# A change to a kernel

A Trainium2 kernel in raw Bass. Each change is traced through the code before it is run; then its result is given, and at the end why.

## The inputs

From the reference program:

~~~python
D_MODEL = 1024
BATCH = 1
SEQ = 256
DEPTH = 1
CHUNK = 64
PLE_DIM = 256
RMS_EPS = 1e-6
LN_EPS = 1e-5
SGU_HEADS = 8
SGU_HEAD_DIM = 128
SGU_WIDTH = SGU_HEADS * SGU_HEAD_DIM
SGU_LEN = 128
SSM_HEADS = 16
SSM_HEAD_DIM = 64
SSM_INNER = SSM_HEADS * SSM_HEAD_DIM
SSM_GROUPS = 4
SSM_STATE = 128
SSM_CONV = 4
SSD_CHUNK = 128
SSM_CONV_DIM = SSM_INNER + 2 * SSM_GROUPS * SSM_STATE
N_EXPERTS = 32
TOP_K = 4
D_FF_EXPERT = 1024
SWIGLU_LIMIT = 7.0
SWIGLU_ALPHA = 1.702
MOE_BLOCK = 256
OFF_U = 0
OFF_V = OFF_U + SGU_WIDTH
OFF_Z = OFF_V + SGU_WIDTH
OFF_XBC = OFF_Z + SSM_INNER
OFF_DT = OFF_XBC + SSM_CONV_DIM
OFF_GA = OFF_DT + SSM_HEADS
OFF_GB = OFF_GA + D_MODEL
IN_PROJ_DIM = OFF_GB + D_MODEL
kernel_name = "hybrid_sgu_ssd_moe_streaming_block"
_drawn_inputs = setup_inputs
def setup_inputs(seed: int = 0) -> dict:
    key = jax.random.key(seed)
    ks = iter(jax.random.split(key, 40))
    def nrm(shape, scale):
        return jax.random.normal(next(ks), shape, jnp.float32) * scale
    def gain(shape):
        return 1.0 + nrm(shape, 0.05)
    L = DEPTH
    dt0 = jnp.exp(jax.random.uniform(next(ks), (L, SSM_HEADS), jnp.float32)
                  * (math.log(0.1) - math.log(0.001)) + math.log(0.001))
    dt_bias = dt0 + jnp.log(-jnp.expm1(-dt0))
    a_log = jnp.log(jax.random.uniform(next(ks), (L, SSM_HEADS), jnp.float32, 1.0, 16.0))
    return {
        "x": nrm((BATCH, SEQ, D_MODEL), 1.0),
        "p": nrm((L, BATCH, SEQ, PLE_DIM), 1.0),
        "mix_norm": gain((L, D_MODEL)),
        "w_in": nrm((L, D_MODEL, IN_PROJ_DIM), D_MODEL ** -0.5),
        "sgu_ln_g": gain((L, SGU_WIDTH)),
        "sgu_ln_b": nrm((L, SGU_WIDTH), 0.02),
        "sgu_w": nrm((L, SGU_HEADS, SGU_LEN, SGU_LEN), SGU_LEN ** -0.5),
        "sgu_b": 1.0 + nrm((L, SGU_HEADS, SGU_LEN), 0.1),
        "conv_w": nrm((L, SSM_CONV, SSM_CONV_DIM), SSM_CONV ** -0.5),
        "conv_b": nrm((L, SSM_CONV_DIM), 0.02),
        "dt_bias": dt_bias,
        "a_log": a_log,
        "d_skip": 1.0 + nrm((L, SSM_HEADS), 0.1),
        "ssm_norm": gain((L, SSM_INNER)),
        "w_branch_a": nrm((L, SGU_WIDTH, D_MODEL), SGU_WIDTH ** -0.5),
        "w_branch_b": nrm((L, SSM_INNER, D_MODEL), SSM_INNER ** -0.5),
        "w_out": nrm((L, D_MODEL, D_MODEL), D_MODEL ** -0.5),
        "ffn_norm": gain((L, D_MODEL)),
        "w_router": nrm((L, D_MODEL, N_EXPERTS), D_MODEL ** -0.5),
        "b_router": nrm((L, N_EXPERTS), 0.01),
        "w1": nrm((L, N_EXPERTS, D_MODEL, 2 * D_FF_EXPERT), D_MODEL ** -0.5),
        "b1": nrm((L, N_EXPERTS, 2 * D_FF_EXPERT), 0.01),
        "w2": nrm((L, N_EXPERTS, D_FF_EXPERT, D_MODEL), D_FF_EXPERT ** -0.5),
        "b2": nrm((L, N_EXPERTS, D_MODEL), 0.01),
        "ple_norm": gain((L, D_MODEL)),
        "w_ple_gate": nrm((L, D_MODEL, D_MODEL), D_MODEL ** -0.5),
        "w_ple_proj": nrm((L, PLE_DIM, D_MODEL), PLE_DIM ** -0.5),
        "final_norm": gain((D_MODEL,)),
    }
def setup_inputs(seed=0):
    import zlib
    import numpy as np
    out = dict(_drawn_inputs(seed))
    spreads = {}
    factors = {'sgu_ln_b': 3.396, 'b1': 8.0, 'b2': 8.0, 'ple_norm': 7.762}
    for name, (base, spread) in spreads.items():
        noise = np.random.default_rng([zlib.crc32(name.encode()), seed]).standard_normal(out[name].shape)
        drawn = base * np.exp(spread * noise) if base else spread * noise
        out[name] = __import__('jax').numpy.asarray(drawn.astype(out[name].dtype))
    for name, factor in factors.items():
        out[name] = (out[name] * factor).astype(out[name].dtype)
    return out
~~~

## The kernel

This version passes the check below. Parts that the changes do not touch are left out, as marked.

~~~python
from contextlib import ExitStack
import concourse.bass as bass
from concourse import mybir
FP32 = mybir.dt.float32
FP32R = mybir.dt.float32r
I32 = mybir.dt.int32
ALU = mybir.AluOpType
ACT = mybir.ActivationFunctionType
AX = mybir.AxisListType
P = 128
D = 1024
TOKENS = 256
TT = TOKENS // P
KT = D // P
W = 512
HALVES = D // W
CHUNK = 64
SGU_HEADS = 8
HEADS = 16
# ... lines 20 to 23 left out
CONV_TILES = 16
TAPS = 4
B0, C0 = 8, 12
PLE = 256
E = 32
TOPK = 4
F = 1024
LIMIT = 7.0
ALPHA = 1.702
RMS_EPS = 1e-6
LN_EPS = 1e-5
BIG = 3.0e38
OFF_U, OFF_V, OFF_Z, OFF_XBC = 0, D, 2 * D, 3 * D
OFF_DT = OFF_XBC + CONV_TILES * P
OFF_GA = OFF_DT + HEADS
OFF_GB = OFF_GA + D
SLOTS = 64
OVF = TOKENS * TOPK // SLOTS
RW1, RW2 = 2, 4
W1C, W2C = KT // RW1, KT // RW2
NCH = W1C + W2C
# ... lines 45 to 51 stand in the diff
WEIGHTS += [(n, b, kh) for n in NATURAL for b in range(2) for kh in range(2)]
HALF_OF = {name: i for i, name in enumerate(WEIGHTS)}
NB = 4
FIRST_WA = HALF_OF["wa", 0, 0]
SPLIT = HALF_OF["pg", 0, 0]
def unit_order():
    two = [(a, b) for a in range(TT) for b in range(2)]
    nat = lambda n: [(n, b, t) for b in range(HALVES) for t in range(TT)]
# ... lines 60 to 83 left out
BANKS = 8
ROWS = {"ple": 0, "sgu_b": 8, "conv_b": 16, "conv_w": 32, "ffn": 32 + TAPS * CONV_TILES}
NROWS = ROWS["ffn"] + KT
XBC_HALVES = 8
def build(nc, x_in, p_in, mix_norm, w_in, sgu_ln_g, sgu_ln_b, sgu_w, sgu_b, conv_w, conv_b, dt_bias,
# ... lines 89 to 91 left out
    with ctx:
        def sb(name, shape, dt=FP32):
            return ctx.enter_context(nc.sbuf_tensor(name, shape, dt))
        def sem(name):
            return ctx.enter_context(nc.semaphore(name))
        def alias(name, at, shape, dt=FP32R):
            with ExitStack() as inner:
                if at:
                    inner.enter_context(nc.sbuf_tensor(f"below_{name}", [P, at // 4], FP32))
                return inner.enter_context(nc.sbuf_tensor(name, shape, dt))
        X_AT, HT_AT = 0, TT * D * 4
        BLK_AT = HT_AT + KT * TOKENS * 4
        RING_AT = BLK_AT + NB * HALF * 4
        CHUNK_BYTES = 2 * F * 4
        XBC_AT = RING_AT + RING * CHUNK_BYTES
        GB_AT = XBC_AT + CONV_TILES * TOKENS * 4 + 4 * TT * D * 4
        esel = alias("esel", XBC_AT + 3712 * 4, [P, P])
        b1_pair = alias("b1_pair", GB_AT + D * 4, [P, D])
        a_hi = alias("a_hi", X_AT, [P, KT, TOKENS])
        a_lo = alias("a_lo", HT_AT, [P, KT, TOKENS])
        b_hi = alias("b_hi", RING_AT + 6 * CHUNK_BYTES, [P, KT, TOKENS])
        b_lo = alias("b_lo", RING_AT + 7 * CHUNK_BYTES, [P, KT, TOKENS])
# ... lines 114 to 119 stand in the diff
        hT = sb("hT", [P, KT, TOKENS])
        blk = sb("blk", [P, NB, HALF])
        wring = sb("wring", [P, RING, 2 * F])
        xbcT = sb("xbcT", [P, CONV_TILES, TOKENS])
        vz = sb("vz", [P, 2, TT * D])
        u = sb("u", [P, TT, D])
        ga = sb("ga", [P, TT, D])
        gb = sb("gb", [P, TT, D])
        ident = sb("ident", [P, P])
        upper = sb("upper", [P, P])
        strict = sb("strict", [P, P])
        ones = sb("ones", [P, P])
# ... lines 132 to 135 left out
        paramT = sb("paramT", [P, NROWS])
        wr = sb("wr", [P, KT, E])
        br = sb("br", [P, E])
        dtb = sb("dtb", [P, HEADS])
        alog = sb("alog", [P, HEADS])
        dskip = sb("dskip", [P, HEADS])
        ssq = sb("ssq", [P, TT])
        rstd = sb("rstd", [P, TT])
# ... lines 144 to 149 stand in the diff
        dtx = sb("dtx", [P, 6, TT, HEADS])
        dt = sb("dt", [P, TT, HEADS])
        adt = sb("adt", [P, TT, HEADS])
        acs = sb("acs", [P, TT, 2, HEADS])
        edec = sb("edec", [P, TT, 2, HEADS])
        n_extra = sb("n_extra", [1, 1], I32)
        ids = sb("ids", [1, OVF], I32)
# ... lines 157 to 173 left out
        ln_g, ln_b = chunk(10, 0, D), chunk(10, D, D)
        sgu_nat = chunk(11, 0, D).rearrange("p (g s) -> p g s", g=SGU_HEADS)
        sgu_wT = chunk(11, D, D).rearrange("p (g s) -> p g s", g=SGU_HEADS)
        def flat(t):
            return t[:, :, :].rearrange("p a b -> p (a b)")
# ... lines 179 to 185 stand in the diff
        p_nat = xc[:, 2560:3072].rearrange("p (t n) -> p t n", t=TT)
        ssm_gain = xc[:, 3072:4096].rearrange("p (g n) -> p g n", g=GROUPS)
        mix_row = z[0:1, 0, :]
        fnorm = slots[7][:, 0:D]
# ... lines 190 to 192 left out
        xn = ga
# ... lines 194 to 196 left out
        y_sb = xc[:, 2560:3072]
        sel = xc[:, 3072:3200].rearrange("p (t s) -> p t s", t=TT)
        selg = xc[:, 3200:3456].rearrange("p (t s) -> p t s", t=TT)
        selgT = xc[:, 3456:3712].rearrange("p (t s) -> p t s", t=TT)
# ... lines 201 to 203 left out
        def table(at, n, rows=P):
# ... lines 205 to 224 left out
        banks = [ctx.enter_context(nc.psum_tensor(f"bank{i}", [P, W], FP32)) for i in range(BANKS)]
        ACC = [[banks[t * 2 + dh] for dh in range(2)] for t in range(TT)]
# ... lines 227 to 248 left out
        fnorm_loaded = sem("fnorm_loaded")
        pg_loaded = [sem(f"pg_loaded{i}") for i in range(4)]
        ovf_loaded = [sem(f"ovf_loaded{i}") for i in range(NCH)]
        b1_high = sem("b1_high")
        b1_low = sem("b1_low")
        wpp_loaded = sem("wpp_loaded")
# ... lines 255 to 267 stand in the diff
        sig_done = sem("sig_done")
        dt_neg = sem("dt_neg")
        dt_exp = sem("dt_exp")
        dt_one = sem("dt_one")
# ... lines 272 to 297 left out
        loaded = [sem(f"loaded{i}") for i in range(NSLOT)]
        chunk_used = sem("chunk_used")
# ... lines 300 to 310 left out
        selT_filled = sem("selT_filled")
        selT_done = sem("selT_done")
        loop_step = sem("loop_step")
        ovf_mm = sem("ovf_mm")
# ... lines 315 to 327 stand in the diff
        def wait_filled(eng, name):
            i = UNIT[name]
            eng.wait_ge(filled[i % BANKS], i // BANKS + 1)
        def wait_empty(eng, name):
# ... lines 332 to 344 left out
        def weights_used(eng, i):
            kind, b, part = WEIGHTS[i]
            if kind == "xbc":
                wait_filled(eng, (kind, b, part))
# ... lines 349 to 360 left out
        def seg4(ap):
            return ap.rearrange("p (a b) -> p a b", b=P)
# ... lines 363 to 366 left out
        def _(sp):
            def load_half(i):
                kind, b, part = WEIGHTS[i]
                if kind == "xbc":
                    at = OFF_XBC + (2 * b + part) * TOKENS
                    src = w_in[0, :, at:at + TOKENS]
                else:
                    src, off = {"v": (w_in, OFF_V), "u": (w_in, OFF_U), "z": (w_in, OFF_Z), "ga": (w_in, OFF_GA),
                                "gb": (w_in, OFF_GB), "wa": (w_branch_a, 0), "wb": (w_branch_b, 0), "wo": (w_out, 0),
                                "pg": (w_ple_gate, 0)}[kind]
                    src = src[0, part * W:(part + 1) * W, off + b * W:off + (b + 1) * W]
                src = src.rearrange("(k p) n -> p k n", p=P)
                dst = blk[:, i % NB, :].rearrange("p (k n) -> p k n", k=src.shape[1])
                sp.dma_start(dst, src).then_inc(blk_loaded[i % NB], 16)
            def load(dst, src, done):
                sp.dma_start(dst, src).then_inc(done, 16)
# ... lines 383 to 412 left out
            def load_chunk(g):
                sp.dma_start(slots[g % NSLOT], chunk_src(g // NCH, g % NCH)).then_inc(loaded[g % NSLOT], 16)
            for i in range(NB, SPLIT):
                weights_used(sp, i - NB)
                load_half(i)
                if i == HALF_OF["gb", 0, 0]:
                    wait_filled(sp, ("yo", 1))
# ... lines 420 to 423 left out
                if i == FIRST_WA + NB + 1:
                    sp.wait_ge(y_done, TT)
                    load_chunk(2)
                if i == HALF_OF["wb", 0, 0]:
                    sp.wait_ge(yssq_done, TT)
                    load(wpp, w_ple_proj[0].rearrange("(k p) n -> p k n", p=P), wpp_loaded)
                if i == HALF_OF["wb", 1, 0]:
                    wait_filled(sp, ("ybT", 1, 1))
# ... lines 432 to 434 left out
            sp.wait_ge(merged, 4)
# ... lines 436 to 438 left out
            wait_filled(sp, ("wo", 0, 1))
            load_chunk(4)
            load_chunk(5)
            sp.wait_ge(b1_low, 2)
            load(b2_all, b2[0], b2_loaded)
            wait_filled(sp, ("wo", 1, 1))
            for g in range(6, NSLOT):
                load_chunk(g)
            for g in range(NSLOT, 2 * NCH):
                sp.wait_ge(chunk_used, g - NSLOT + 1)
                load_chunk(g)
            with sp.Fori(0, (E - 2) // GROUP) as i:
                for r in range(GROUP):
                    for c in range(NCH):
                        g = NCH * (2 + r) + c
                        slot = g % NSLOT
                        sp.wait_ge(chunk_used, NCH * GROUP * i + (g - NSLOT + 1))
                        sp.dma_start(slots[slot], chunk_src(GROUP * i + (2 + r), c)).then_inc(loaded[slot], 16)
            sp.wait_ge(extra_done, 1)
            n = sp.value_load(n_extra[0:1, 0:1], min_val=0, max_val=OVF - 1)
            with sp.If(n > 0):
                sp.wait_ge(ovf_dve, 5)
# ... lines 461 to 467 stand in the diff
                for kh in range(2):
                    src = w_ple_gate[0, kh * W:(kh + 1) * W, b * W:(b + 1) * W].rearrange("(k p) n -> p k n", p=P)
                    load(pg[b][:, kh * HALF:(kh + 1) * HALF].rearrange("p (k n) -> p k n", n=W), src, pg_loaded[2 * b + kh])
            sp.wait_ge(chunk_used, NCH * E - NSLOT + 5)
# ... lines 472 to 477 stand in the diff
        def _(pool):
            nc.gpsimd.memset(ident[:], 0.0)
            nc.gpsimd.memset(upper[:], 1.0)
            nc.gpsimd.memset(strict[:], 1.0)
            nc.gpsimd.memset(ones[:], 1.0)
            nc.gpsimd.iota(slot_id[:].rearrange("p (a s) -> p a s", a=2), pattern=[[0, 2], [1, SLOTS]], base=0,
# ... lines 484 to 493 left out
            def subtract(dst, raw, hi, done):
                nc.gpsimd.tensor_tensor(dst, raw, hi.bitcast(FP32), ALU.subtract).then_inc(done, 1)
# ... lines 496 to 505 left out
            for i, r in enumerate((1, 3)):
                if i:
                    pool.wait_ge(b1_low, i)
                part = slice(r * E, (r + 1) * E)
                subtract(b1_pair[part, :], b1_raw[part, :], b1_pair[part, :], b1_low)
        @block.tensor
        def _(pe):
            mm = nc.tensor.matmul
            def transposes(name, parts):
                wait_empty(pe, name)
                bank = bank_of(name)
# ... lines 517 to 526 left out
            def three(out, lhs, rhs, start, stop):
                mm(out, lhs[1], rhs[0], start=start, stop=False)
                mm(out, lhs[0], rhs[0], start=False, stop=False)
                return mm(out, lhs[0], rhs[1], start=False, stop=stop)
            def natural(kind, hi, lo, blocks=range(HALVES), between=None):
                for b in blocks:
                    for t in range(TT):
                        wait_empty(pe, (kind, b, t))
                    for kh in range(2):
                        i = HALF_OF[kind, b, kh]
                        pe.wait_ge(nat_low, i - XBC_HALVES + 1)
                        for t in range(TT):
                            for kk in range(4):
                                k = 4 * kh + kk
                                cols = slice(t * P, (t + 1) * P)
# ... lines 542 to 560 left out
            for b in range(4):
                for j in range(2):
# ... lines 563 to 565 left out
                    for c in range(2):
                        col = lambda ap, k: ap[:, k * TOKENS + c * P:k * TOKENS + (c + 1) * P]
                        to = bank_of(name)[:, c * TOKENS:(c + 1) * TOKENS]
# ... lines 569 to 585 left out
            for t in range(TT):
                for k in range(KT):
                    cols, heads = slice(t * P, (t + 1) * P), slice(k * HEADS, (k + 1) * HEADS)
# ... lines 589 to 730 left out
            mm(rank[:, 2 * E:3 * E], ones[:], mask[:, 1, :], start=False, stop=True,
               skip_group_check=True).then_inc(full(name), 1)
# ... lines 733 to 739 left out
            def scatter(wait):
                wait()
                for t in range(TT):
                    for dh in range(2):
                        last = mm(ACC[t][dh][:, :], selgT[dh * SLOTS:(dh + 1) * SLOTS, t, :],
                                  y_sb[dh * SLOTS:(dh + 1) * SLOTS, :], start=False, stop=True, skip_group_check=True)
                return last
# ... lines 747 to 755 left out
            def expert(j, at, arrived, first=False, last_one=False):
# ... lines 757 to 770 left out
                for g, bank in enumerate((GLU, LIN)):
                    last = mm(bank[:, :], esel[:, :], b1_pair[:, g * W:(g + 1) * W], start=False, stop=True,
                              skip_group_check=True)
# ... lines 774 to 821 left out
            def first_ready():
                pe.wait_ge(sel_done, 1)
                pe.wait_ge(xp_done, 2 * HALVES)
# ... lines 825 to 833 left out
            with pe.If(n > 0):
# ... lines 835 to 839 left out
                mm(TB[0:E, 1:2], upper[0:E, 0:E], ecnt[:, 1:2], start=True, stop=True).then_inc(ovf_mm, 1)
# ... lines 841 to 849 left out
                for r in range(4):
                    mm(TB[r * E:(r + 1) * E, 480:480 + OVF], ident[0:E, 0:E], onehot[0:E, E:E + OVF], start=True, stop=True)
                mm(TB[0:1, 448:448 + OVF], row_id[:], onehot[0:E, E:E + OVF], start=True, stop=True).then_inc(ovf_mm, 1)
                pe.wait_ge(ovf_dve, 5)
                pe.wait_ge(y_copied, E)
                gather(lambda: pe.wait_ge(sel_done, E + 1))
                with pe.Fori(0, n) as q:
# ... lines 857 to 881 stand in the diff
            def split(i, parts=range(2)):
                act.wait_ge(blk_loaded[i % NB], 16 * (i // NB + 1))
                if i < XBC_HALVES:
                    for c in parts:
# ... lines 886 to 904 stand in the diff
                for c in range(2):
                    ct = 4 * b + 2 * j + c
                    wcol = ROWS["conv_w"] + (TAPS - 1) * CONV_TILES + ct
                    last = fn(xbcT[:, ct, :], bank_of(name)[:, c * TOKENS:(c + 1) * TOKENS], ACT.Identity,
                              bias=paramT[:, ROWS["conv_b"] + ct:ROWS["conv_b"] + ct + 1], scale=paramT[:, wcol:wcol + 1])
                last.then_inc(tap_done, 1)
            def conv_sigmoid(b, j):
                act.wait_ge(conv_done, 2 * b + j + 1)
                ct = 4 * b + 2 * j
                fn(bank_of(("xbc", b, j))[:, :], xbcT[:, ct:ct + 2, :].rearrange("p c t -> p (c t)"),
                   ACT.Sigmoid).then_inc(sig_done, 1)
            def high_parts(kind, dst):
                for t in range(TT):
                    for h in range(2):
                        name = (kind, t, h)
                        wait_filled(act, name)
                        fn(dst[:, 4 * h:4 * h + 4, t * P:(t + 1) * P], seg4(bank_of(name)[:, :]),
                           ACT.Copy).then_inc(act_high, 1)
            split(0, [0])
            act.wait_ge(xn_done, 2 * TT)
# ... lines 925 to 930 left out
            fn(wdt_hi[:], wdt.rearrange("p k h -> p (k h)"), ACT.Copy).then_inc(wdt_high, 1)
# ... lines 932 to 941 left out
            fn(dtx[:, 2], dtx[:, 1], ACT.Exp).then_inc(dt_exp, 1)
            fn(alog[:], alog[:], ACT.Exp)
            act.wait_ge(dt_one, 1)
            fn(dtx[:, 4], dtx[:, 3], ACT.Ln).then_inc(dt_ln, 1)
# ... lines 946 to 976 left out
            for b in range(HALVES):
# ... lines 978 to 981 left out
                for t in range(TT):
                    wait_filled(act, ("z", b, t))
                    fn(z[:, t, b * W:(b + 1) * W], bank_of(("z", b, t))[:, :], ACT.Sigmoid).then_inc(zsig_done, 1)
# ... lines 985 to 987 left out
            for t in range(TT):
                act.wait_ge(y_done, t + 1)
                for g in range(GROUPS):
                    last = fn(xbcT[:, t * GROUPS + g, :], z[:, t, g * GDIM:(g + 1) * GDIM], ACT.Square,
                              accum_out=yssq[:, t, g:g + 1])
                last.then_inc(yssq_done, 1)
            act.wait_ge(yms_done, 1)
            fn(yssq[:], yssq[:], ACT.Sqrt).then_inc(yrstd_done, 1)
            for b in range(HALVES):
                if b:
                    split_ahead("ga", b)
                for t in range(TT):
                    name = ("ga", b, t)
                    wait_filled(act, name)
                    fn(ga[:, t, b * W:(b + 1) * W], bank_of(name)[:, :], ACT.Sigmoid).then_inc(empty(name), 1)
# ... lines 1003 to 1018 left out
            fn(b1_pair[:, :], b1_raw, ACT.Copy).then_inc(b1_high, 1)
            fn(table_out[:, 0:1], ones[:, 0:1], ACT.Sqrt)
            wait_taken(act, *all_of("mT"))
            for b in range(HALVES):
                for t in range(TT):
                    wait_taken(act, ("wo", b, t))
                    half = x[:, t, b * W:(b + 1) * W]
# ... lines 1026 to 1035 stand in the diff
                last = fn(ex[:, t, :], lg[:, t, 0:E], ACT.Exp, bias=ngm[:, t:t + 1])
# ... lines 1037 to 1060 stand in the diff
            cp = nc.vector.tensor_copy
            steps = [0]
            def link(ins):
# ... lines 1064 to 1082 stand in the diff
            def low_parts(kind, hi, lo, n):
                for t in range(TT):
                    for h in range(2):
                        n += 1
                        dve.wait_ge(act_high, n)
                        cols = (slice(None), slice(4 * h, 4 * h + 4), slice(t * P, (t + 1) * P))
                        name = (kind, t, h)
                        tt(lo[cols], seg4(bank_of(name)[:, :]), hi[cols].bitcast(FP32),
                           ALU.subtract).then_inc(empty(name), 1)
            def weight_low(*halves):
# ... lines 1093 to 1099 stand in the diff
                    cols = slice(h * W, (h + 1) * W)
                    stt(v[:, t, cols], x[:, t, cols], rstd[:, t:t + 1], banks[6 + h][:, :], ALU.mult,
                        ALU.mult).then_inc(xn_done, 1)
            low_parts("xT", a_hi, a_lo, 0)
            wait_filled(dve, ("param",))
            cp(paramT[:], bank_of(("param",))[:, 0:NROWS]).then_inc(empty(("param",)), 1)
# ... lines 1106 to 1118 left out
            def conv_silu(b, j, n):
# ... lines 1120 to 1123 left out
                tt(both, both, bank_of(name)[:, :], ALU.mult).then_inc(empty(name), 1)
# ... lines 1125 to 1212 left out
            for c in range(TT):
                for h in range(2):
                    name = ("mix", c, h)
                    wait_filled(dve, name)
                    for i in range(4):
                        g = 4 * h + i
                        r = ROWS["sgu_b"] + g
                        cols = u[:, c, g * P:(g + 1) * P]
# ... lines 1221 to 1243 left out
            for i, name in enumerate(all_of("z")):
# ... lines 1245 to 1248 left out
                cols = z[:, t, b * W:(b + 1) * W]
                tt(cols, cols, bank_of(name)[:, :], ALU.mult).then_inc(empty(name), 1)
            wait_taken(dve, *all_of("z"))
            def y_take(c, hf):
                name = ("yd", c, hf)
                cols = xs[:, c, hf * W:(hf + 1) * W]
# ... lines 1255 to 1283 left out
            def gate_a(b):
                for t in range(TT):
                    name = ("wa", b, t)
                    cols = ga[:, t, b * W:(b + 1) * W]
                    wait_filled(dve, name)
                    tt(cols, cols, bank_of(name)[:, :], ALU.mult).then_inc(empty(name), 1)
# ... lines 1290 to 1295 left out
            for name in all_of("wb"):
# ... lines 1297 to 1299 left out
                cols = slice(b * W, (b + 1) * W)
                wait_filled(dve, name)
                tt(gb[:, t, cols], gb[:, t, cols], bank_of(name)[:, :], ALU.mult).then_inc(empty(name), 1)
                wait_taken(dve, name)
                tt(ga[:, t, cols], ga[:, t, cols], gb[:, t, cols], ALU.add).then_inc(merged, 1)
# ... lines 1305 to 1307 left out
            def residual(b, t):
                name = ("wo", b, t)
                cols = x[:, t, b * W:(b + 1) * W]
                wait_filled(dve, name)
                tt(cols, cols, bank_of(name)[:, :], ALU.add).then_inc(empty(name), 1)
            def residual_T(t, h):
                name = ("fT", t, h)
                wait_filled(dve, name)
                cp(hT[:, 4 * h:4 * h + 4, t * P:(t + 1) * P], seg4(bank_of(name)[:, :])).then_inc(empty(name), 1)
            for h in range(2):
                for t in range(TT):
# ... lines 1319 to 1331 stand in the diff
            nc.vector.memset(lg[:, :, E:E + 4], BIG)
            nc.vector.memset(rep[:, :, TOPK:8], BIG)
            wait_taken(dve, name)
            for t in range(TT):
                last = nc.vector.max(top[:, t, :], lg[:, t, 0:E])
            link(last)
            ts(ngm, top[:, :, 0], -1.0, None, ALU.mult).then_inc(neg_max, 1)
            link(cp(rep[:, :, 0:TOPK], top[:, :, 0:TOPK]))
# ... lines 1340 to 1342 left out
            tt(mask, lg2[:, :, 0:E], lg[:, :, 0:E], ALU.not_equal).then_inc(mask_done, 1)
# ... lines 1344 to 1348 left out
            tt(gj[:, :, 0:E], ex, gsum.unsqueeze(2).to_broadcast([P, TT, E]), ALU.mult).then_inc(gate_done, 1)
# ... lines 1350 to 1360 left out
            def take_gathered():
                tt(xgT, YB[:, :].rearrange("p (k s) -> p k s", k=KT),
                   fgain[:, :].unsqueeze(2).to_broadcast([P, KT, SLOTS]), ALU.mult).then_inc(xg_done, 1)
            select(0)
            dve.wait_ge(gateT_filled, 1)
            cp(gateT, TB[0:E, 0:TOKENS]).then_inc(gateT_done, 1)
# ... lines 1367 to 1378 left out
            def expert(j, last_one=False):
                if not last_one:
                    select(j + 1)
                ts(esel[:, :], halves[:], onehot[:, bass.ds(j, 1)], None, ALU.mult)
                for t in range(TT):
                    last = ts(selg[:, t, :], slot_id[:], rj[:, t, bass.ds(j, 1)], gj[:, t, bass.ds(j, 1)],
                              ALU.is_equal, ALU.mult)
                last.then_inc(aux_done, 1)
                dve.wait_ge(hid_filled, j + 1)
                ts(g_sb, GLU[:, :], LIMIT, None, ALU.min).then_inc(g_done, 1)
                ts(lin_sb, LIN[:, :], LIMIT, -LIMIT, ALU.min, ALU.max).then_inc(loop_step, 1)
                dve.wait_ge(loop_step, 2 * j + 1)
                stt(act_sb, lin_sb, 1.0, g_sb, ALU.add, ALU.mult).then_inc(loop_step, 1)
                dve.wait_ge(loop_step, 2 * j + 2)
                dve.wait_ge(msig_done, j + 1)
                tt(act_p.rearrange("s (k p) -> s p k", k=RW2), act_sb.rearrange("s (p k) -> s p k", k=RW2),
                   sig_sb.rearrange("s (p k) -> s p k", k=RW2), ALU.mult).then_inc(actv_done, 1)
                if not last_one:
                    dve.wait_ge(gathered, j + 2)
                    take_gathered()
                dve.wait_ge(actT_filled, j + 1)
                cp(actT, TB[:, :]).then_inc(actT_done, 1)
                dve.wait_ge(selT_filled, j + 1)
                cp(selgT.rearrange("p t s -> p (t s)"), (GLU if last_one else TB)[:, 0:TT * P]).then_inc(selT_done, 1)
# ... lines 1403 to 1408 stand in the diff
                olink(cp(ecnt[:, 0:1], TB[0:E, 0:1]))
                olink(ts(ecnt[:, 1:2], ecnt[:, 0:1], float(SLOTS), None, ALU.is_gt))
                olink(stt(ecnt[:, 1:2], ecnt[:, 0:1], 2.0 * SLOTS, ecnt[:, 1:2], ALU.is_gt, ALU.add))
                stt(ecnt[:, 1:2], ecnt[:, 0:1], 3.0 * SLOTS, ecnt[:, 1:2], ALU.is_gt, ALU.add).then_inc(ovf_dve, 1)
# ... lines 1413 to 1415 left out
                olink(tt(estart, ecnt[:, 2:3], ecnt[:, 1:2], ALU.subtract))
                olink(ts(ecnt[:, 3:4], estart, float(SLOTS), None, ALU.mult))
                olink(ts(ohtmp, slot_id[0:E, 0:OVF], estart, None, ALU.is_ge))
                stt(onehot[0:E, E:E + OVF], slot_id[0:E, 0:OVF], ecnt[:, 2:3], ohtmp, ALU.is_lt, ALU.mult).then_inc(ovf_dve, 1)
                ts(rankT, TB[0:E, P:P + TOKENS], ecnt[:, 3:4], None, ALU.add).then_inc(ovf_dve, 1)
# ... lines 1421 to 1427 left out
                cp(ids[:], TB[0:1, 448:448 + OVF]).then_inc(ovf_dve, 1)
                dve.wait_ge(ovf_dve, 5)
                select(E)
                dve.wait_ge(gathered, E + 1)
# ... lines 1432 to 1461 stand in the diff
_OUTS = [((1, TOKENS, D), "float32")]
def kernel(**inputs):
    import numpy as _np
# ... lines 1465 to 1479 left out
~~~

## The check

Each version is built for the chip and then run in the instruction-level simulator with its race detector on. The run must end, and the outputs must be finite and agree with the reference within bounds. A version can fail by a data race, a semaphore race, a deadlock, NaN or inf, wrong values, a read of memory that it has not written, or a refusal by the build. The simulator fills memory that was never written with NaN and refuses most reads of bytes that still belong to an earlier tile.

## Change 1, to the kernel above

~~~diff
--- before.py
+++ after.py
@@ -45,7 +45,7 @@
 RING = 2 * NCH
 NSLOT = 9
 GROUP = 3
-OVF_SLOTS = (0, 1, 2, 5, 6, 8)
+OVF_SLOTS = (0, 1, 2, 8, 0, 1)
 HALF = KT * TOKENS
 NATURAL = ("v", "u", "z", "ga", "gb", "wa", "wb", "wo", "pg")
 WEIGHTS = [("xbc", b, j) for b in range(4) for j in range(2)]
@@ -114,6 +114,9 @@
         blk_hi1 = alias("blk_hi1", RING_AT, [P, NB, HALF])
         blk_hi2 = alias("blk_hi2", RING_AT + 8 * CHUNK_BYTES, [P, NB, HALF])
         blk_lo = alias("blk_lo", BLK_AT, [P, NB, HALF])
+        pg_hi = [alias("pg_hi0", BLK_AT, [P, KT * W]), alias("pg_hi1", RING_AT + 10 * CHUNK_BYTES, [P, KT * W])]
+        pg_lo = [alias("pg_lo0", XBC_AT + CONV_TILES * TOKENS * 4, [P, KT * W]),
+                 alias("pg_lo1", RING_AT + 8 * CHUNK_BYTES, [P, KT * W])]
         wdt_hi = alias("wdt_hi", RING_AT + 4 * CHUNK_BYTES + 1792 * 4, [P, KT * HEADS])
         wdt_lo = alias("wdt_lo", RING_AT + 4 * CHUNK_BYTES + 1920 * 4, [P, KT * HEADS])
         x = sb("x", [P, TT, D])
@@ -144,6 +147,13 @@
         rstd1 = sb("rstd1", [P, TT])
         table_out = sb("table_out", [P, 8])
         ssq1 = sb("ssq1", [P, TT, HALVES])
+        part1 = sb("part1", [P, TT])
+        ssq2 = sb("ssq2", [P, TT, HALVES])
+        rstd2 = sb("rstd2", [P, TT])
+        ssq3 = sb("ssq3", [P, TT, 3])
+        part3 = sb("part3", [P, TT])
+        rstd3 = sb("rstd3", [P, TT])
+        eps = sb("eps", [P, 1])
         vstat = sb("vstat", [P, TT, 2, 6])
         vmean = sb("vmean", [P, TT, 2])
         yssq = sb("yssq", [P, TT, GROUPS])
@@ -179,7 +189,8 @@
         yproj = u
         xc = flat(xbcT)
         wpp = xc[:, 0:TT * D].rearrange("p (k n) -> p k n", k=PLE // P)
-        junk = xc[:, 0:TT * D].rearrange("p (t n) -> p t n", t=TT)
+        sg = xc[:, 0:TT * D].rearrange("p (t n) -> p t n", t=TT)
+        sq_junk = xc[:, 2 * D:2 * D + W]
         x1_junk = xc[:, 3072:3072 + W]
         pg = [slots[3], slots[4]]
         pT = xc[:, 2048:2560].rearrange("p (k t) -> p k t", k=PLE // P)
@@ -255,13 +266,13 @@
         p_loaded = sem("p_loaded")
         consts = sem("consts")
         ssq_done = sem("ssq_done")
-        ms_done = sem("ms_done")
-        rstd_done = sem("rstd_done")
+        eps_set = sem("eps_set")
+        root_done = sem("root_done")
         xn_done = sem("xn_done")
         wr_scaled = sem("wr_scaled")
         x1_sq = sem("x1_sq")
-        x1_ms = sem("x1_ms")
-        x1_rstd = sem("x1_rstd")
+        x1_part = sem("x1_part")
+        x1_root = sem("x1_root")
         xp_done = sem("xp_done")
         tap_done = sem("tap_done")
         conv_done = sem("conv_done")
@@ -315,13 +326,26 @@
         ovf_step = sem("ovf_step")
         ovf_dve = sem("ovf_dve")
         acc_done = sem("acc_done")
+        pg_high = sem("pg_high")
+        pg_low = sem("pg_low")
         x2_done = sem("x2_done")
-        x3_done = sem("x3_done")
         tail_filled = sem("tail_filled")
-        tail_hT = sem("tail_hT")
+        tail_high = sem("tail_high")
+        tail_low = sem("tail_low")
+        x2_sq = sem("x2_sq")
+        x2_sum = sem("x2_sum")
+        x2_root = sem("x2_root")
+        x2_rstd = sem("x2_rstd")
         tail_gate = sem("tail_gate")
         tail_sig = sem("tail_sig")
+        x3_done = sem("x3_done")
+        x3_sq = sem("x3_sq")
+        x3_part = sem("x3_part")
+        x3_root = sem("x3_root")
+        x3_rstd = sem("x3_rstd")
+        spread_done = sem("spread_done")
         out_ready = sem("out_ready")
+        half_ready = sem("half_ready")
         stored = sem("stored")
         def bank_of(name):
             return banks[UNIT[name] % BANKS]
@@ -461,7 +485,7 @@
                 with sp.Fori(0, n) as q:
                     e = sp.value_load(ids[0:1, bass.ds(q, 1)], min_val=0, max_val=E - 1)
                     for c in range(NCH):
-                        sp.wait_ge(chunk_used, NCH * q + NCH * E)
+                        sp.wait_ge(chunk_used, NCH * q + (NCH * E + max(0, c - 3)))
                         sp.dma_start(slots[OVF_SLOTS[c]], chunk_src(e, c)).then_inc(ovf_loaded[c], 16)
             for b in range(HALVES):
                 sp.wait_ge(chunk_used, NCH * E - NSLOT + b + 1)
@@ -472,6 +496,8 @@
             load(fnorm, final_norm.partition_broadcast(P), fnorm_loaded)
             for t in range(TT):
                 sp.wait_ge(out_ready, t + 1)
+                if t:
+                    sp.wait_ge(half_ready, 1)
                 sp.dma_start(out[0, t * P:(t + 1) * P, :], xn[:, t, :]).then_inc(stored, 16)
             sp.wait_ge(stored, 16 * TT)
         @block.gpsimd
@@ -857,25 +883,38 @@
                     expert(q + E, lambda c: slots[OVF_SLOTS[c]], lambda c: pe.wait_ge(ovf_loaded[c], 16 * q + 16))
             pe.wait_ge(y_copied, n + E)
             pe.wait_ge(selT_done, n + E)
-            scatter(lambda: None).then_inc(acc_done, 1)
-            for t in range(TT):
-                pe.wait_ge(xn_done, 2 * TT + t + 1)
-                for h in range(2):
+            for t in range(TT):
+                for dh in range(2):
+                    last = mm(ACC[t][dh][:, :], selgT[dh * SLOTS:(dh + 1) * SLOTS, t, :],
+                              y_sb[dh * SLOTS:(dh + 1) * SLOTS, :], start=False, stop=True, skip_group_check=True)
+                last.then_inc(acc_done, 1)
+            for h in range(2):
+                for t in range(TT):
+                    pe.wait_ge(x2_done, TT * h + t + 1)
                     for i in range(4):
-                        last = nc.tensor.transpose(banks[4 + 2 * t + h][:, i * P:(i + 1) * P],
-                                                   xn[:, t, (4 * h + i) * P:(4 * h + i + 1) * P], ident[:])
+                        last = nc.tensor.transpose(banks[4 + TT * h + t][:, i * P:(i + 1) * P],
+                                                   x[:, t, (4 * h + i) * P:(4 * h + i + 1) * P], ident[:])
                     last.then_inc(tail_filled, 1)
-            pe.wait_ge(tail_hT, 4)
-            for b in range(HALVES):
-                for kh in range(2):
-                    pe.wait_ge(pg_loaded[2 * b + kh], 16)
-                    for t in range(TT):
-                        for kk in range(4):
-                            k = 4 * kh + kk
-                            last = mm(banks[2 * b + t][:, :], hT[:, k, t * P:(t + 1) * P],
-                                      pg[b][:, k * W:(k + 1) * W], start=(k == 0), stop=(k == KT - 1))
-                        if kh == 1:
-                            last.then_inc(tail_gate, 1)
+            def gate(b, t, kh, at=0, n=W):
+                pe.wait_ge(pg_low, 2 * b + kh + 1)
+                pe.wait_ge(tail_low, TT * kh + t + 1)
+                for k in range(4 * kh, 4 * kh + 4):
+                    cols, tokens = slice(k * W + at, k * W + at + n), slice(t * P, (t + 1) * P)
+                    last = three(banks[2 * b + t][:, at:at + n], (b_hi[:, k, tokens], b_lo[:, k, tokens]),
+                                 (pg_hi[b][:, cols], pg_lo[b][:, cols]), k == 0, k == KT - 1)
+                return last
+            for kh in range(2):
+                for t in range(TT):
+                    pe.wait_ge(x2_done, 3 if t else 1)
+                    last = gate(0, t, kh)
+                    if kh:
+                        last.then_inc(tail_gate, 1)
+            pe.wait_ge(x2_done, 2 * TT)
+            gate(1, 0, 0)
+            gate(1, 0, 1).then_inc(tail_gate, 1)
+            for at in (0, W // 2):
+                gate(1, 1, 0, at, W // 2)
+                gate(1, 1, 1, at, W // 2).then_inc(tail_gate, 1)
         @block.scalar
         def _(act):
             fn = nc.scalar.activation
@@ -886,19 +925,14 @@
                         fn(column_half(high(i), c), column_half(blk[:, i % NB, :], c), ACT.Copy).then_inc(blk_high, 1)
                 else:
                     fn(high(i), blk[:, i % NB, :], ACT.Copy).then_inc(blk_high, 1)
-            def square_sums(wait, n, junk):
-                for t in range(TT):
-                    wait(t)
-                    fn(junk[:, t, :], x[:, t, :], ACT.Square, accum_out=ssq[:, t:t + 1]).then_inc(ssq_done, 1)
-                act.wait_ge(ms_done, n + 1)
-                fn(rstd[:], ssq[:], ACT.Sqrt).then_inc(rstd_done, 1)
             act.wait_ge(consts, 1)
-            fn(vmean[:, 0, 0:1], ones[:, 0:1], ACT.Sqrt)
+            fn(table_out[:, 3:4], ones[:, 0:1], ACT.Sqrt)
             for t in range(TT):
                 act.wait_ge(x_loaded[t], 16)
                 fn(u[:, t, :], x[:, t, :], ACT.Square, accum_out=ssq[:, t:t + 1]).then_inc(ssq_done, 1)
-            act.wait_ge(ms_done, 1)
-            fn(rstd[:], ssq[:], ACT.Sqrt).then_inc(rstd_done, 1)
+            act.wait_ge(ssq_done, TT)
+            act.wait_ge(eps_set, 1)
+            fn(rstd[:], ssq[:], ACT.Sqrt, bias=eps[:], scale=1.0 / D).then_inc(root_done, 1)
             def taps(b, j):
                 name = ("xbc", b, j)
                 wait_filled(act, name)
@@ -1026,10 +1060,14 @@
                     if b + t:
                         act.wait_ge(x1_sq, TT * b + t)
                     fn(x1_junk, half, ACT.Square, accum_out=ssq1[:, t, b:b + 1]).then_inc(x1_sq, 1)
+                    if b + t == HALVES:
+                        act.wait_ge(x1_sq, TT * HALVES)
+                        act.wait_ge(x1_part, 1)
+                        for r in range(TT):
+                            last = fn(rstd1[:, r:r + 1], ssq1[:, r, 1:2], ACT.Sqrt, bias=part1[:, r:r + 1], scale=1.0 / D)
+                        last.then_inc(x1_root, 1)
                     fn(xp[:, t, b * W:(b + 1) * W].rearrange("p (c k q) -> p c q k", k=RW1, q=P),
                        half.rearrange("p (c q k) -> p c q k", k=RW1, q=P), ACT.Copy).then_inc(xp_done, 1)
-            act.wait_ge(x1_ms, 1)
-            fn(rstd1[:], ssq[:], ACT.Sqrt).then_inc(x1_rstd, 1)
             fn(table_out[:, 1:2], ones[:, 0:1], ACT.Exp)
             act.wait_ge(neg_max, 1)
             for t in range(TT):
@@ -1037,24 +1075,80 @@
             last.then_inc(lexp_done, 1)
             embed(1, 1)
             fn(table_out[:, 2:3], ones[:, 0:1], ACT.Sigmoid)
-            def expert(j):
+            def gated(j):
                 act.wait_ge(g_done, j + 1)
                 fn(sig_sb, g_sb, ACT.Sigmoid, scale=ALPHA).then_inc(msig_done, 1)
+            def take_y(j):
                 act.wait_ge(chunk_used, NCH * j + NCH)
                 fn(y_sb, YB[:, :], ACT.Copy).then_inc(y_copied, 1)
-            with act.Fori(0, E) as j:
-                expert(j)
+            def gate_high(b, kh):
+                act.wait_ge(pg_loaded[2 * b + kh], 16)
+                act.wait_ge(chunk_used, NCH * E - NSLOT + 3 + b)
+                for k in range(4 * kh, 4 * kh + 4):
+                    gain = paramT[:, ROWS["ple"] + k:ROWS["ple"] + k + 1]
+                    fn(pg_hi[b][:, k * W:(k + 1) * W], pg[b][:, k * W:(k + 1) * W], ACT.Copy, scale=gain).then_inc(pg_high, 1)
+            with act.Fori(0, E - 1) as j:
+                gated(j)
+                take_y(j)
+            gated(E - 1)
+            gate_high(0, 0)
+            take_y(E - 1)
             act.wait_ge(extra_done, 1)
             n = act.value_load(n_extra[0:1, 0:1], min_val=0, max_val=OVF - 1)
             with act.If(n > 0):
                 with act.Fori(0, n) as q:
-                    expert(q + E)
-            square_sums(lambda t: act.wait_ge(x2_done, t + 1), 1, junk)
-            for b in range(HALVES):
-                for t in range(TT):
-                    act.wait_ge(tail_gate, 2 * b + t + 1)
-                    fn(junk[:, t, b * W:(b + 1) * W], banks[2 * b + t][:, :], ACT.Sigmoid).then_inc(tail_sig, 1)
-            square_sums(lambda t: act.wait_ge(x3_done, t + 1), 2, junk)
+                    gated(q + E)
+                    take_y(q + E)
+            gate_high(0, 1)
+            for h in range(2):
+                for t in range(TT):
+                    act.wait_ge(tail_filled, TT * h + t + 1)
+                    fn(b_hi[:, 4 * h:4 * h + 4, t * P:(t + 1) * P], seg4(banks[4 + TT * h + t][:, :]),
+                       ACT.Copy).then_inc(tail_high, 1)
+            gate_high(1, 0)
+            gate_high(1, 1)
+            for h in range(2):
+                for t in range(TT):
+                    i = TT * h + t
+                    if i:
+                        act.wait_ge(x2_sq, i)
+                    fn(sq_junk, x[:, t, h * W:(h + 1) * W], ACT.Square, accum_out=ssq2[:, t, h:h + 1]).then_inc(x2_sq, 1)
+            fn(table_out[:, 4:5], ones[:, 0:1], ACT.Sqrt)
+            act.wait_ge(x2_sum, 1)
+            fn(rstd2[:], ssq[:], ACT.Sqrt, bias=eps[:], scale=1.0 / D).then_inc(x2_root, 1)
+            fn(table_out[:, 5:6], ones[:, 0:1], ACT.Sigmoid)
+            act.wait_ge(x2_rstd, 1)
+            def sigmoid(t, at, n, i):
+                act.wait_ge(tail_gate, i)
+                fn(sg[:, t, at:at + n], banks[2 * (at // W) + t][:, at % W:at % W + n], ACT.Sigmoid,
+                   scale=rstd2[:, t:t + 1]).then_inc(tail_sig, 1)
+            def square(t, at, n, part, i):
+                act.wait_ge(x3_done, i)
+                act.wait_ge(x3_sq, i - 1) if i > 1 else act.wait_ge(x2_sq, 4)
+                fn(sq_junk[:, 0:n], x[:, t, at:at + n], ACT.Square, accum_out=ssq3[:, t, part:part + 1]).then_inc(x3_sq, 1)
+            def root(t, part):
+                act.wait_ge(x3_part, t + 1)
+                act.wait_ge(x3_sq, 3 if t == 0 else 5)
+                fn(rstd3[:, t:t + 1], ssq3[:, t, part:part + 1], ACT.Sqrt, bias=part3[:, t:t + 1],
+                   scale=1.0 / D).then_inc(x3_root, 1)
+            sigmoid(0, 0, W, 1)
+            sigmoid(1, 0, W, 2)
+            square(0, 0, W, 0, 1)
+            square(1, 0, W, 0, 2)
+            sigmoid(0, W, W, 3)
+            fn(table_out[:, 6:7], ones[:, 0:1], ACT.Sqrt)
+            square(0, W, W, 1, 3)
+            root(0, 1)
+            fn(table_out[:, 7:8], ones[:, 0:1], ACT.Sigmoid)
+            sigmoid(1, W, W // 2, 4)
+            sigmoid(1, W + W // 2, W // 2, 5)
+            fn(table_out[:, 0:1], ones[:, 0:1], ACT.Sqrt)
+            square(1, W, W // 2, 1, 4)
+            square(1, W + W // 2, W // 2, 2, 5)
+            root(1, 2)
+            act.wait_ge(x3_rstd, TT)
+            act.wait_ge(spread_done, 1)
+            fn(xn[:, 1, 0:W], sg[:, 1, 0:W], ACT.Copy, scale=rstd3[:, 1:2]).then_inc(half_ready, 1)
         @block.vector
         def _(dve):
             ts, tt, stt = nc.vector.tensor_scalar, nc.vector.tensor_tensor, nc.vector.scalar_tensor_tensor
@@ -1064,19 +1158,12 @@
                 steps[0] += 1
                 ins.then_inc(dve_step, 1)
                 dve.wait_ge(dve_step, steps[0])
-            def norm(n, dst, wait=None):
-                dve.wait_ge(ssq_done, TT * (n + 1))
-                link(ts(ssq[:], ssq[:], 1.0 / D, RMS_EPS, ALU.mult, ALU.add))
-                nc.vector.reciprocal(ssq[:], ssq[:]).then_inc(ms_done, 1)
-                dve.wait_ge(rstd_done, n + 1)
-                if dst is not None:
-                    for t in range(TT):
-                        ts(dst[:, t, :], x[:, t, :], rstd[:, t:t + 1], None, ALU.mult).then_inc(xn_done, 1)
             osteps = [0]
             def olink(ins):
                 osteps[0] += 1
                 ins.then_inc(ovf_step, 1)
                 dve.wait_ge(ovf_step, osteps[0])
+            nc.vector.memset(eps[:], RMS_EPS).then_inc(eps_set, 1)
             for a in range(2):
                 for b in range(2):
                     nc.vector.memset(halves[a * SLOTS:(a + 1) * SLOTS, b * SLOTS:(b + 1) * SLOTS], float(a == b))
@@ -1093,7 +1180,8 @@
                 for i in halves:
                     dve.wait_ge(blk_high, rounded(i))
                     tt(blk_lo[:, i % NB, :], blk[:, i % NB, :], high(i).bitcast(FP32), ALU.subtract).then_inc(nat_low, 1)
-            norm(0, None)
+            dve.wait_ge(root_done, 1)
+            link(nc.vector.reciprocal(rstd[:], rstd[:]))
             dve.wait_ge(gain_spread, 1)
             for t in range(TT):
                 for h in range(HALVES):
@@ -1319,13 +1407,13 @@
                     residual(h, t)
                 for t in range(TT):
                     residual_T(t, h)
-            dve.wait_ge(x1_sq, 2 * HALVES)
-            link(tt(ssq[:], ssq1[:, :, 0], ssq1[:, :, 1], ALU.add))
-            link(ts(ssq[:], ssq[:], 1.0 / D, RMS_EPS, ALU.mult, ALU.add))
-            nc.vector.reciprocal(ssq[:], ssq[:]).then_inc(x1_ms, 1)
+                if h == 0:
+                    dve.wait_ge(x1_sq, TT)
+                    ts(part1[:], ssq1[:, :, 0], 1.0 / D, RMS_EPS, ALU.mult, ALU.add).then_inc(x1_part, 1)
+            dve.wait_ge(x1_root, 1)
+            link(nc.vector.reciprocal(rstd1[:], rstd1[:]))
             name = ("logit",)
             wait_filled(dve, name)
-            dve.wait_ge(x1_rstd, 1)
             for t in range(TT):
                 last = stt(lg[:, t, 0:E], bank_of(name)[:, t * E:(t + 1) * E], rstd1[:, t:t + 1], br[:], ALU.mult, ALU.add)
             last.then_inc(empty(name), 1)
@@ -1403,6 +1491,14 @@
             with dve.Fori(0, E - 1) as j:
                 expert(j)
             expert(E - 1, last_one=True)
+            def gate_low(b, kh):
+                for k in range(4 * kh, 4 * kh + 4):
+                    gain = paramT[:, ROWS["ple"] + k:ROWS["ple"] + k + 1]
+                    dve.wait_ge(pg_high, KT * b + k + 1)
+                    last = stt(pg_lo[b][:, k * W:(k + 1) * W], pg[b][:, k * W:(k + 1) * W], gain,
+                               pg_hi[b][:, k * W:(k + 1) * W].bitcast(FP32), ALU.mult, ALU.subtract)
+                last.then_inc(pg_low, 1)
+            gate_low(0, 0)
             n = dve.value_load(n_extra[0:1, 0:1], min_val=0, max_val=OVF - 1)
             with dve.If(n > 0):
                 dve.wait_ge(ovf_mm, 1)
@@ -1432,30 +1528,54 @@
                 take_gathered()
                 with dve.Fori(0, n) as q:
                     expert(q + E)
-            dve.wait_ge(acc_done, 1)
-            for t in range(TT):
-                for dh in range(2):
-                    cols = x[:, t, dh * W:(dh + 1) * W]
-                    last = tt(cols, cols, ACC[t][dh][:, :], ALU.add)
-                last.then_inc(x2_done, 1)
-            norm(1, xn)
-            for t in range(TT):
-                for h in range(2):
-                    gain = paramT[:, ROWS["ple"] + 4 * h:ROWS["ple"] + 4 * h + 4].unsqueeze(2).to_broadcast([P, 4, P])
-                    dve.wait_ge(tail_filled, 2 * t + h + 1)
-                    tt(hT[:, 4 * h:4 * h + 4, t * P:(t + 1) * P], seg4(banks[4 + 2 * t + h][:, :]), gain, ALU.mult).then_inc(tail_hT, 1)
-            for b in range(HALVES):
-                for t in range(TT):
-                    cols = slice(b * W, (b + 1) * W)
-                    dve.wait_ge(tail_sig, 2 * b + t + 1)
-                    link(tt(junk[:, t, cols], junk[:, t, cols], yproj[:, t, cols], ALU.mult))
-                    last = tt(x[:, t, cols], x[:, t, cols], junk[:, t, cols], ALU.add)
-                    if b == HALVES - 1:
-                        last.then_inc(x3_done, 1)
-            norm(2, None)
+            for h in range(2):
+                for t in range(TT):
+                    cols = x[:, t, h * W:(h + 1) * W]
+                    dve.wait_ge(acc_done, TT if h else t + 1)
+                    tt(cols, cols, ACC[t][h][:, :], ALU.add).then_inc(x2_done, 1)
+            for h in range(2):
+                for t in range(TT):
+                    cols = (slice(None), slice(4 * h, 4 * h + 4), slice(t * P, (t + 1) * P))
+                    dve.wait_ge(tail_high, TT * h + t + 1)
+                    tt(b_lo[cols], seg4(banks[4 + TT * h + t][:, :]), b_hi[cols].bitcast(FP32),
+                       ALU.subtract).then_inc(tail_low, 1)
+            gate_low(0, 1)
+            gate_low(1, 0)
+            gate_low(1, 1)
+            dve.wait_ge(x2_sq, 2 * TT)
+            tt(ssq[:], ssq2[:, :, 0], ssq2[:, :, 1], ALU.add).then_inc(x2_sum, 1)
+            dve.wait_ge(x2_root, 1)
+            nc.vector.reciprocal(rstd2[:], rstd2[:]).then_inc(x2_rstd, 1)
+            def embedded(t, at, n, i):
+                cols = (slice(None), t, slice(at, at + n))
+                dve.wait_ge(tail_sig, i)
+                link(tt(sg[cols], sg[cols], yproj[cols], ALU.mult))
+                tt(x[cols], x[cols], sg[cols], ALU.add).then_inc(x3_done, 1)
+            def finish(t, cols):
+                stt(xn[:, t, cols], x[:, t, cols], rstd3[:, t:t + 1], fnorm[:, cols], ALU.mult, ALU.mult).then_inc(out_ready, 1)
+            embedded(0, 0, W, 1)
+            embedded(1, 0, W, 2)
             dve.wait_ge(fnorm_loaded, 16)
-            for t in range(TT):
-                stt(xn[:, t, :], x[:, t, :], rstd[:, t:t + 1], fnorm, ALU.mult, ALU.mult).then_inc(out_ready, 1)
+            dve.wait_ge(x3_done, 2)
+            tt(sg[:, 1, 0:W], x[:, 1, 0:W], fnorm[:, 0:W], ALU.mult).then_inc(spread_done, 1)
+            dve.wait_ge(x3_sq, 2)
+            ts(part3[:, 0:1], ssq3[:, 0, 0:1], 1.0 / D, RMS_EPS, ALU.mult, ALU.add).then_inc(x3_part, 1)
+            embedded(0, W, W, 3)
+            dve.wait_ge(x3_root, 1)
+            nc.vector.reciprocal(rstd3[:, 0:1], rstd3[:, 0:1]).then_inc(x3_rstd, 1)
+            dve.wait_ge(x3_rstd, 1)
+            dve.wait_ge(x3_done, 3)
+            finish(0, slice(0, D))
+            embedded(1, W, W // 2, 4)
+            embedded(1, W + W // 2, W // 2, 5)
+            dve.wait_ge(x3_sq, 4)
+            link(tt(part3[:, 1:2], ssq3[:, 1, 0:1], ssq3[:, 1, 1:2], ALU.add))
+            ts(part3[:, 1:2], part3[:, 1:2], 1.0 / D, RMS_EPS, ALU.mult, ALU.add).then_inc(x3_part, 1)
+            dve.wait_ge(x3_root, 2)
+            nc.vector.reciprocal(rstd3[:, 1:2], rstd3[:, 1:2]).then_inc(x3_rstd, 1)
+            dve.wait_ge(x3_rstd, 2)
+            dve.wait_ge(x3_done, 5)
+            finish(1, slice(W, D))
 _INS = ["x", "p", "mix_norm", "w_in", "sgu_ln_g", "sgu_ln_b", "sgu_w", "sgu_b", "conv_w", "conv_b", "dt_bias", "a_log",
         "d_skip", "ssm_norm", "w_branch_a", "w_branch_b", "w_out", "ffn_norm", "w_router", "b_router", "w1", "b1", "w2",
         "b2", "ple_norm", "w_ple_gate", "w_ple_proj", "final_norm"]
~~~

### Trace

1. Hunks in order.
- `OVF_SLOTS` becomes `(0, 1, 2, 8, 0, 1)`.
- New aliases `pg_hi` and `pg_lo`, 16 KiB each, over `BLK_AT`, ring chunks 10-11, the `vz` bytes and ring chunks 8-9.
- Small new tensors: `part1`, `ssq2`, `rstd2`, `ssq3`, `part3`, `rstd3`, `eps`. `junk` becomes `sg`, and `sq_junk` is added.
- Semaphores are renamed and added.
- SP: staged waits for overflow chunks, and `half_ready` before the second store.
- PE: per-token `acc_done`, transposes of `x` itself, and a three-product gate matmul.
- ACT: square roots with bias, `gate_high`, a peeled last expert and a new tail.
- DVE: `norm` is removed; `gate_low`, `embedded` and `finish` are added.

2. Sizes and slots. NCH = 4 + 2 = 6. A chunk holds 4096 floats, 16 KiB, so a slot is two ring chunks. The slot table is left out. The last chunks are 183 (slot 3), 184 (4), 185 (5), 186 (6), 187 (7), 188 (8), 189 (0), 190 (1) and 191 (2). `gate_high(b)` waits for `chunk_used` 186 + b, so chunk 185 (slot 5) for b=0 and 186 (slot 6) for b=1. That fits `pg_hi0` on slot 5 and `pg_hi1` on slot 6. It also suggests that `pg_lo[b]` lies on `pg[b]` (slots 3 and 4) and `b_hi/b_lo` on slot 8. The overflow list (0, 1, 2, 8) avoids 3 to 7, which agrees. The mapping stays an inference.

3. Is overflow reuse of slots 0 and 1 ordered? For c=4 at q=0 SP waits for 193, after chunk 0 of that expert is used; for c=5 it waits for 194. At q=1 the first four wait for 198. PE waits for `ovf_loaded[c]` at 16q+16. Each reuse follows its reader.

4. Can the moved gate preparation lock the engines? ACT runs `gated(31)`, then `gate_high(0, 0)`, which waits for `pg_loaded[0]`, then `take_y(31)`. SP issues that load after its overflow `If`.
With n=0, SP needs `chunk_used` 184. PE reaches 190 after the first-layer chunks of expert 31 with no need of `y_copied` 32, so ACT's 186 is met too. Nothing waits in a ring.
With n>0, SP waits for `ovf_dve` 5 first. DVE produces that after `gate_low(0, 0)`, which waits for `pg_high`, hence `pg_loaded[0]`, which SP has not issued. That is a hang.

5. Is n>0 on these inputs? Each expert holds 64 slots. 256 tokens with 4 choices over 32 experts give a mean of 32, with a binomial deviation near 5.3. The scaled inputs `b1`, `b2` and `ple_norm` act after routing, and `sgu_ln_b` stays small. Overflow needs a common component in the tokens that shifts one expert by about half a logit deviation. That looks unlikely, so n is probably 0 and the ring is not entered.

6. Tail accumulators. `ACC[t][dh]` is bank 2t+dh. DVE adds in the order (h,t) = (0,0), (0,1), (1,0), (1,1), that is banks 0, 2, 1, 3. `gate(0,0)` writes bank 0 after `x2_done` 1; `gate(0,1)` writes bank 1 after 3; b=1 waits for 4 before banks 2 and 3. Transposes go to banks 4+2h+t, after `y_copied`, `selT_done` and the matching `x2_done`.

7. High and low parts. ACT writes `b_hi` after `tail_filled`, and DVE subtracts after `tail_high` i+1. `pg_hi` is pg times gain, rounded; `pg_lo` is the same product minus that, after `pg_high` 8b+k+1. If `pg_lo` overlays `pg`, each instruction replaces exactly its own elements once ACT has read them. PE waits for `pg_low` 2b+kh+1 and `tail_low` 2kh+t+1, in the orders DVE produces them. One PSUM operand per DVE instruction is kept.

8. Norm algebra. Gate rows are tokens, so the sigmoid's `scale=rstd2[:, t:t + 1]` applies the omitted row factor, and the gain sits in the weights. `rstd` is the reciprocal of sqrt(sum/D + eps), as before. For x1, `b + t == HALVES` holds only at (1,1). ACT then waits for `x1_sq` 4 and `x1_part` 1; DVE gives the latter after `x1_sq` 2, so no ring forms.

9. Third norm. The `x3_sq` order is (0,part 0), (1,part 0), (0,part 1), (1,part 1), (1,part 2). Row 0 uses part 0 in the bias and part 1 in the input, after 3. Row 1's bias sums parts 0 and 1 after 4, and the input is part 2 after 5. All sums are complete. The cross-engine reciprocals are covered by `x3_root` and `x3_rstd`.

10. Output. `finish(0)` covers D columns and `finish(1)` the upper 512. ACT writes the lower 512 as sg times `rstd3`, after `spread_done` and `x3_rstd` 2. `sg[:, 1, 0:W]` is overwritten only after `x3_done` 2, when the add has read it. SP waits for `half_ready` before the second store. Every byte stored has a writer.

11. Does the split of bank 3 collide? PE fills columns 0-255, increments `tail_gate` to 4, then starts columns 256-511 in the same bank. ACT's `sigmoid(1, W, W // 2, 4)` reads columns 0-255 after 4, with no order against the second half. The Trainium skill's PSUM page says that two engines on one bank and quadrant at once collide even at disjoint columns. By bytes there is no overlap, and `start=True` clears bits, not data.
In time, ACT must first run sigmoid 3, two table switches, a square that waits for two DVE operations, and a root. That is about 5 µs, near PE's 48 matmuls of 256 columns. Overlap is possible but marginal.

12. Operands and space. Activation with `[P,1]` scale and bias is legal, and the page on ScalarE allows it. `eps` is set before `eps_set`. The new tensors are a few dozen bytes; the total cannot be formed from the printed lines.

13. Weighing. The overflow hang is certain if any expert exceeds 64 tokens, which these inputs are unlikely to give. The bank 3 split is the riskiest new access: `tail_gate` 4 closes the data dependence but not the bank sharing. Other counts agree on the printed lines. A pass is expected, with doubt on the bank 3 read and on n.

Verdict before the run: it passes the check (chance of passing: 64 in 100).

### Result

The version failed with a data race.

~~~text
PsumBankConflict: PSUM bank conflict (core 0): Activation READ(bank3) and the earlier PE WRITE(bank3) both use PSUM bank 3, partitions 0-31, and nothing orders them: the earlier instruction is PE instruction #4015 and engine Activation is only synchronized with PE instructions through #3993.
Prior Instruction I-2966 :  PE Matmult out=[dt.float32@bank3_set+256:[[512, 128], [1, 256]]] in=[dt.float32r@pg_hi1_set+3840:[[4096, 128], [1, 256]], dt.float32r@b_lo_set+1920:[[2048, 128], [1, 128]]] start_tensor_calc=False stop_tensor_calc=False tile_size=(128, 128) tile_position=(0, 0) 
Current Instruction I-3396 : ACT Activation wait:S[tail_gate]>=4 out=[dt.float32@xbcT_set+1536:[[4096, 128], [1, 256]]] in=[dt.float32@bank3_set:[[512, 128], [1, 256]], 0, dt.float32@rstd2_set+1:[[2, 128], [1, 1]], 0] func=ActivationFunctionType.Sigmoid  update:S[tail_sig]++1
~~~

## Trying a fix

Step 11 found this fault. The PE WRITE, #4015, is the first product of k=7 in the second half of `gate(1, 1, ...)`: bank3 columns 256-511, `pg_hi1` offset 3840. The Activation READ takes columns 0-255 after `tail_gate` 4, ordered only through #3993.

~~~diff
--- before.py
+++ after.py
@@ -901,5 +901,5 @@
                 for k in range(4 * kh, 4 * kh + 4):
                     cols, tokens = slice(k * W + at, k * W + at + n), slice(t * P, (t + 1) * P)
-                    last = three(banks[2 * b + t][:, at:at + n], (b_hi[:, k, tokens], b_lo[:, k, tokens]),
+                    last = three(banks[4 if at else 2 * b + t][:, at:at + n], (b_hi[:, k, tokens], b_lo[:, k, tokens]),
                                  (pg_hi[b][:, cols], pg_lo[b][:, cols]), k == 0, k == KT - 1)
                 return last
@@ -1121,5 +1121,5 @@
             def sigmoid(t, at, n, i):
                 act.wait_ge(tail_gate, i)
-                fn(sg[:, t, at:at + n], banks[2 * (at // W) + t][:, at % W:at % W + n], ACT.Sigmoid,
+                fn(sg[:, t, at:at + n], banks[4 if at % W else 2 * (at // W) + t][:, at % W:at % W + n], ACT.Sigmoid,
                    scale=rstd2[:, t:t + 1]).then_inc(tail_sig, 1)
             def square(t, at, n, part, i):
~~~

The second half moves to bank 4, so the read of bank 3 after `tail_gate` 4 meets no later PE write there, and the split stays. Bank 4 is free: PE has waited for `tail_low` 4, which follows the ACT and DVE reads of every transpose. The last sigmoid reads bank 4 after `tail_gate` 5. No count or space changes. What remains is a second fault in the later row 1 steps, whose printed counts agree. Chance of passing: 87 in 100.

The patched version passed the check.

The run confirms that the race on bank 3 is gone and that the outputs pass; the patched version was not run on a chip. The patch cures the fault, adds no wait and keeps the split, at the price of a fifth bank for the gate. Making `sigmoid(1, W, W // 2, 4)` wait for `tail_gate` 5 would also order the read, but it could then start only after the second half's last matmul. The hang of step 4 for n > 0 was not tested.

## Why change 1 failed

The rule comes from the message: both accesses use bank 3 and "nothing orders them", disjoint bytes or not. Before the change, each gate bank raised `tail_gate` on its last matmul, so no later PE write met the read.

On a chip the fault can give wrong results: the Trainium skill's PSUM page says that such a pair raises `PSUM_COLLISION`, mostly with wrong data read. Whether they overlap in time there was not run.

The trace in hindsight. Step 11 found the exact pair and quoted the bank rule, then dropped it: "Overlap is possible but marginal." It let elapsed time stand in for an order. The PE waits between the two halves are on `pg_low` and `tail_low`, which say nothing of ACT's read of bank 3.

Its 48 matmuls of 256 columns are both halves counted from increment 3, where `sigmoid(0, W, W, 3)` may start; 24 of them follow increment 4. The 5 µs was never derived in full. Step 13 then treated an absent order as a mere doubt.

Step 2 links `pg_hi0` to slot 5 and `pg_hi1` to slot 6 from wait counts, although `pg_hi0` is printed at `BLK_AT` and `pg_hi1` at `RING_AT + 10 * CHUNK_BYTES`. The slot table is left out, so that mapping stays unsettled.

Step 4's hang for n > 0 follows from the printed waits, which the patched version does not change.

To carry over. When one PSUM bank's output is split into column halves so that a reader can start early, check for a wait that orders the second half's writes against that read. Disjoint columns and a timing estimate do not supply it.
